# A change to a kernel

A Trainium2 kernel in raw Bass. Each change is traced through the code before it is run; then its result is given, and at the end why.

## The inputs

From the reference program:

~~~python
D_MODEL = 1024
BATCH = 1
SEQ = 512
DEPTH = 2
DEC_BATCH = 8
DEC_SEQ = 1
PAST_LEN = 4096
PAGE_SIZE = 128
N_MIXERS = 2
N_S5 = (DEPTH + 1) // 2
N_HG = DEPTH // 2
S5_GROUP = 16
S5_GROUPS = D_MODEL // S5_GROUP
S5_STATE = 64
S5_DT_MIN = 0.001
S5_DT_MAX = 0.1
HG_DK = 128
HG_HEADS = D_MODEL // HG_DK
HG_DV = D_MODEL // HG_HEADS
HG_WIDTH = HG_HEADS * HG_DK
HG_CHUNK = 64
N_MEM = 256
MEM_HEADS = 4
MEM_HD = D_MODEL // MEM_HEADS
FFN_DIM = 2816
EPS = 1e-6
kernel_name = "hybrid_s5_hgrn2_macaron_memxattn_step"
~~~

The reference program's inputs, by name, type and shape:

~~~text
x_prompt: float32 [1, 512, 1024]
x_sample: float32 [8, 1, 1024]
mem_prompt: float32 [1, 256, 1024]
state_s5_re: float32 [1, 8, 64, 64]
state_s5_im: float32 [1, 8, 64, 64]
state_hgrn: float32 [1, 8, 8, 128, 128]
cache_mem_k: float32 [2, 8, 256, 4, 256]
cache_mem_v: float32 [2, 8, 256, 4, 256]
ffn1_norm: float32 [2, 1024]
ffn1_w_in: float32 [2, 1024, 5632]
ffn1_w_out: float32 [2, 2816, 1024]
mix_norm: float32 [2, 1024]
xattn_norm: float32 [2, 1024]
mem_norm: float32 [2, 1024]
xattn_w_q: float32 [2, 1024, 1024]
xattn_w_kv: float32 [2, 1024, 2048]
xattn_w_o: float32 [2, 1024, 1024]
ffn2_norm: float32 [2, 1024]
ffn2_w_in: float32 [2, 1024, 5632]
ffn2_w_out: float32 [2, 2816, 1024]
s5_a_re: float32 [1, 64, 64]
s5_a_im: float32 [1, 64, 64]
s5_log_dt: float32 [1, 64]
s5_b_re: float32 [1, 64, 64, 16]
s5_b_im: float32 [1, 64, 64, 16]
s5_c_re: float32 [1, 64, 16, 64]
s5_c_im: float32 [1, 64, 16, 64]
s5_d: float32 [1, 64, 16]
s5_w_glu: float32 [1, 1024, 2048]
hg_w_in: float32 [1, 1024, 4096]
hg_lb_logits: float32 [2, 1024]
hg_norm: float32 [1, 128]
hg_w_out: float32 [1, 1024, 1024]
final_norm: float32 [1024]
~~~

## The kernel

This version passes the check below. Parts that the changes do not touch are left out, as marked.

~~~python
import math
import numpy as np
import concourse.bass as bass
from concourse import mybir
F32 = mybir.dt.float32
F32R = mybir.dt.float32r
I32 = mybir.dt.int32
ALU = mybir.AluOpType
ACT = mybir.ActivationFunctionType
AX = mybir.AxisListType
P = 128
D = 1024
KD = D // P
SEQ = 512
NS = 8
NT = SEQ + NS
HT = NT // 2
TF = SEQ // 2
TR = NT - TF
DEPTH = 2
FFN = 2816
FH = FFN // P // 2
# ... lines 23 to 37 left out
class Chain:
    def __init__(self, eng, sem):
        self.eng, self.sem, self.n, self.off = eng, sem, 0, 0
# ... lines 41 to 47 left out
    def done(self, turns):
# ... lines 49 to 53 left out
class Groups:
    def __init__(self, groups, filled, emptied, banks=4):
        self.groups, self.filled, self.emptied, self.banks = groups, filled, emptied, banks
    def before(self, q, engine):
        return sum(g[2] == engine for g in self.groups[:q])
# ... lines 59 to 71 left out
    def emptied_of(self, eng, what, a):
        q = self.at(what, a)
        eng.wait_ge(self.emptied[self.groups[q][2]], self.before(q + 1, self.groups[q][2]))
    def first(self, what):
        return next(q for q, g in enumerate(self.groups) if g[0] == what)
    def at(self, what, a):
        return next(q for q, g in enumerate(self.groups) if g[:2] == (what, a))
    def after(self, what):
        return 1 + max(q for q, g in enumerate(self.groups) if g[0] == what)
def streams():
    out = []
    for block, layer in BLOCKS:
        if block in ("ffn1", "ffn2"):
            for half in range(2):
                out += [(f"{block}_in{half}", layer, FH, KD), (f"{block}_out{half}", layer, 4, FH)]
        elif block == "s5":
            out += [("glu", layer, 8, KD)]
        elif block == "hgrn":
            out += [("hg_in", layer, 2 * HH, KD), ("hg_out", layer, 4, KD)]
# ... lines 91 to 93 left out
LAST = {"ffn1": "ffn1_out1", "ffn2": "ffn2_out1", "s5": "glu", "hgrn": "hg_out", "xattn": "xo"}
FIRST = {"ffn1": "ffn1_in0", "ffn2": "ffn2_in0", "hgrn": "hg_in", "xattn": "xq"}
def trunk_kernel(nc, i_, o_):
    ST = streams()
    first_pair, at_pair = {}, 0
    for name, layer, pairs, _ in ST:
# ... lines 100 to 104 left out
    norm_of = {(FIRST[b], l): r for r, (b, l) in enumerate(BLOCKS) if b in FIRST}
    norm_after = {(LAST[b], l): r + 1 for r, (b, l) in enumerate(BLOCKS)}
    split_norms = [r for r, (b, l) in enumerate(BLOCKS) if b in FIRST]
    gain_after = {k: r for k, r in norm_after.items() if r in split_norms}
    def at(name, shape, dtype, offset):
        return nc.alloc_sbuf_tensor_at(name, shape, dtype, offset=offset)
# ... lines 111 to 115 left out
    FRONT, REAR = TF * 4, 1152
    o_ah = off; off += 2 * KD * (FRONT + REAR)
    o_al = o_ah + KD * (FRONT + REAR)
    o_eps = off - (REAR - TR * 4)
    o_hid = off
    off += 2 * FH * (FRONT + REAR)
    CH = FH * P * 4
# ... lines 123 to 130 left out
    assert off <= nc.sbuf_usable_end, (off, nc.sbuf_usable_end)
    assert o_ah % 256 == 0 and o_hid % 256 == 0 and o_wh % 256 == 64 and o_wl % 256 == 64
    def split_tokens(name, kt, offset):
        step = kt * FRONT
        front = [at(f"{name}_front_{e}", [P, kt, TF], F32R, offset + e * step) for e in range(2)]
        offset += 2 * step
        rear = [at(f"{name}_rear_{e}", [P, kt, REAR // 4], F32R, offset + e * kt * REAR)[:, :, 0:TR] for e in range(2)]
        return tuple((front[e], rear[e]) for e in range(2))
    xT = at("xT", [P, KD, NT], F32, o_x)
    a_hi, a_lo = split_tokens("a", KD, o_ah)
    raw = at("raw", [P, 2, FH, P], F32, o_raw)
    w_hi = at("w_hi", [P, 2, FH, P], F32R, o_wh)
    w_lo8 = at("w_lo8", [P, 2, KD, P], F32R, o_wl)
    FREE_LOW = 2 * KD - FH
    w_lo11 = [at(f"w_lo11_{j}", [P, FH, P], F32R, o_wl + j * (2 * KD - FH) * P * 4) for j in range(2)]
    f_hi, f_lo = split_tokens("f", FH, o_hid)
# ... lines 147 to 152 stand in the diff
    eps = at("eps", [P, 2], F32, o_eps)
    spare = eps[:, 1:2]
    vec = at("vec", [P, NVEC], F32, o_const + 1024)
# ... lines 156 to 163 left out
    assert s == o_zeros
    kT = [at(f"kT{l}", [P, KD, NM], F32, o_kv + l * 16384) for l in range(DEPTH)]
    vM = [at(f"vM{l}", [P, 2, D], F32, o_kv + l * 16384 + 8192) for l in range(DEPTH)]
    xin = at("xin", [P, 4, D], F32, o_hid)
    xsin = at("xsin", [NS, D], F32, o_hid + 16384)
    vrows = at("vrows", [P, P], F32, o_hid + 28672)
    x_sum = at("x_sum", [P, 8], F32, o_hid + 29184)
    x_dev = at("x_dev", [P, 8], F32, o_hid + 29216)
    x_inv = at("x_inv", [P, 8], F32, o_hid + 29248)
    x_sq = [at(f"x_sq{u}", [P, D], F32, offset) for u, offset in enumerate(
        (o_tmp + 3 * TILE, o_tmp + 5 * TILE, o_tmp + TILE, o_hid + 20480, o_hid + 24576))]
    mT = at("mT", [P, KD, NM], F32, o_kv)
    min_ = at("min_", [P, 2, D], F32, o_kv + 8192)
# ... lines 177 to 190 left out
           for l in range(DEPTH)]
    kst = [[at(f"kst{l}{e}", [P, 2, P], F32, (o_wh + e * CH + rest, o_kv + 10240 + 1024 * e)[l]) for e in range(2)]
           for l in range(DEPTH)]
# ... lines 194 to 200 stand in the diff
           for q in range(7)] for l in range(DEPTH)]
    K_SLOT = [v if v < 12 else v - 4 for v in range(2 * NS)]
# ... lines 203 to 212 stand in the diff
    nmx = at("nmx", [P, 8, 2], F32, c); c += 64
# ... lines 214 to 220 stand in the diff
    hgK = [at(f"hgK{e}", [P, NT], F32, c + e * TILE) for e in range(2)]; c += 2 * TILE
    hgV = [at(f"hgV{e}", [P, NT], F32, c + e * TILE) for e in range(2)]; c += 2 * TILE
    hgG = [at(f"hgG{e}", [P, NT], F32, c + e * TILE) for e in range(2)]; c += 2 * TILE
# ... lines 224 to 233 left out
    assert c <= o_kv + 12288
    hS = at("hS", [P, NHC, P], F32, o_kv + 12288)
    lvl = [at(f"lvl{u}", [P, SEQ], F32, o_hid + KD * HTILE + 2048 * u) for u in range(len(LEVELS))]
    assert KD * HTILE + 2048 * len(LEVELS) <= FH * HTILE
    hO = at("hO", [P, KD, HTILE // 4], F32, o_hid + FH * HTILE)[:, :, 0:NT]
    c = o_hid + (FH + KD) * HTILE
# ... lines 240 to 242 left out
    assert c <= o_hid + 2 * FH * HTILE
# ... lines 244 to 249 left out
    assert c <= o_zeros + 512
    sX = at("sX", [UC, SG // 2, CS, SC], F32, o_hid)
    sY = at("sY", [YC, 4, CS, P], F32, o_hid)
    sFH = at("sFH", [P, 2, NJ, 1 + UC], F32, o_hid + 16384)
# ... lines 254 to 270 left out
    assert c <= o_s0 + 33408
# ... lines 272 to 283 left out
    assert c <= o_al
    rotR = at("rotR", [P, NJ // 2, 1 + UC], F32, o_ah)
    rotC = [at(f"rotC{h}", [P, NJ // 2, NC], F32, (o_al + 12288, o_hid + 37120)[h]) for h in range(2)]
    rotS = [at(f"rotS{h}", [P, NJ // 2, NC], F32, (o_tmp + 5 * TILE, o_hid + 41216)[h]) for h in range(2)]
# ... lines 288 to 294 left out
    u32 = at("u32", [P, KD, NT], F32, o_al)
# ... lines 296 to 303 left out
    yout = at("yout", [P, 4, D], F32, o_hid)
    ysout = at("ysout", [NS, D], F32, o_hid + 16384)
    lin = nc.alloc_psum_tensor("lin", [P, 2, 2, 512], F32)
    mis = nc.alloc_psum_tensor("mis", [P, 4, 512], F32)
    def lflat(j):
        return lin[:, j].rearrange("p a n -> p (a n)")[:, 512 - TF:512 + TR]
    def lpart(j, half):
        return lin[:, j, 1, 0:TR] if half else lin[:, j, 0, 512 - TF:512]
    COLS = (slice(0, TF), slice(TF, NT))
    def low_weights(n, j):
        return w_lo11[j][:] if ST[n][3] == FH else w_lo8[:, j]
# ... lines 315 to 318 left out
    def sem(name):
        return nc.alloc_semaphore(name)
# ... lines 321 to 330 left out
    squares_done = sem("squares_done")
    sums_done = sem("sums_done")
    root_done = sem("root_done")
# ... lines 334 to 339 stand in the diff
    s5_rows, s5_bin, s5_cin, s5_small = sem("s5_rows"), sem("s5_bin"), sem("s5_cin"), sem("s5_small")
    s5_sin, s5_phase, s5_square, s5_inverse = sem("s5_sin"), sem("s5_phase"), sem("s5_square"), sem("s5_inverse")
    s5_packed, row_scale = sem("s5_packed"), sem("row_scale")
# ... lines 343 to 354 left out
    for l in range(DEPTH):
        xa.append(dict(fill=sem(f"xa_fill{l}"), void={"dve": sem(f"xa_void_dve{l}"), "act": sem(f"xa_void_act{l}")},
                       max=sem(f"xa_max{l}"), prob=sem(f"xa_prob{l}"), pv=sem(f"xa_pv{l}"), o_hi=sem(f"xa_o_hi{l}")))
# ... lines 358 to 381 left out
    def weights(n, i, j):
        name, layer, _, kt = ST[n]
        if name[:3] == "ffn" and name[4:7] == "_in":
            half = int(name[7])
            w, c = i_[f"ffn{name[3]}_w_in"][layer], (i + half * FH) * P + j * FFN
        elif name[:3] == "ffn":
            half = int(name[8])
            w = i_[f"ffn{name[3]}_w_out"][layer][half * FH * P:(half + 1) * FH * P, :]
            c = (2 * i + j) * P
        elif name == "glu":
            return i * P, i_["s5_w_glu"][0].rearrange("(k p) (a n) -> p k a n", p=P, a=2)[:, :, 1 - j, :]
        elif name == "hg_in":
            w, c = i_["hg_w_in"][0], i // 2 * P + (2 + j if i % 2 else 1 - j) * D
        elif name == "hg_out":
# ... lines 396 to 403 left out
    def over_pairs(eng, n, body, hook=None):
        name, layer, pairs, _ = ST[n]
# ... lines 406 to 416 left out
    def chunk_after(n, j, last):
        if j == 0 or not last:
            return n
        return n + 1 if n + 1 < len(ST) and ST[n + 1][0] != "glu" else None
    def late_low(n, j, last):
        after = chunk_after(n, j, last)
        return after is not None and (ST[n][3] == FH or ST[after][3] == FH)
    LOW_PARTS = [n + 1 for n in range(len(ST) - 1) if ST[n][3] == FH and ST[n + 1][0] != "glu"]
    def hg_chunk(h, ahead):
        return number("hg_in", 1) if 2 * h + ahead < 2 * HH else number("hg_out", 1)
    def from_hidden(name):
        return FH if name[:3] == "ffn" and "_out" in name else KD if name in ("glu", "xo", "hg_out") else 0
    def hidden_before(n):
        return sum(from_hidden(s_[0]) for s_ in ST[:n])
    def number(name, layer=0):
        return next(n for n, s_ in enumerate(ST) if s_[:2] == (name, layer))
    def gate_base(n):
        per = {"ffn1_in0": FH, "ffn1_in1": FH, "ffn2_in0": FH, "ffn2_in1": FH, "hg_in": 2 * HH}
        return sum(per.get(s_[0], 0) for s_ in ST[:n])
# ... lines 436 to 448 left out
    KV_STEP = {("ffn1_in0", 1, i): i - 1 for i in range(1, FH)}
    KV_STEP.update({("ffn1_in1", 1, i): FH - 1 + i for i in range(KV - FH + 1)})
    LB_DIFF, LB_EXP, LB = (("ffn1_in1", 1, i) for i in (7, 8, 9))
    KV_OPEN, KV_CLOSE = ("ffn1_in0", 1, 0), ("ffn1_in1", 1, KV - FH + 1)
# ... lines 453 to 477 left out
    def rows_of(bank):
        return bank[:, 0:2 * P].rearrange("p (d h c) -> p h d c", d=2, h=MH)[:, :, :, 0:NS]
    XA_SCALE = 1.0 / math.sqrt(D // MH)
    made = []
    for h in range(HH + 2):
# ... lines 483 to 493 left out
        if 0 <= g < HH:
            made += [("D", (g, 0), "dve"), ("D", (g, 1), "dve"), ("B", (g, 0), "dve"), ("B", (g, 1), "dve")]
# ... lines 496 to 521 left out
    made += [("FU", q, "dve" if q % 2 else "act") for q in range(8)] + [("h0", 0, "dve")]
# ... lines 523 to 531 left out
        if u == 6:
            made += [("hs1", 0, "dve")]
    made += [("y", (7, e), "act") for e in range(2)]
# ... lines 535 to 540 stand in the diff
        if q + 1 == S5G.after("FU"):
            S5_ORDER += [("kv", c) for c in KV_AFTER[None]]
        if what == "Y" and a[1] == 1:
# ... lines 544 to 560 left out
    s5_norm = next((r for r, (b, l) in enumerate(BLOCKS) if b == "s5"), None)
    def times(eng, link, out_r, out_i, ar_, ai_, br_, bi_, tmp):
        link(eng.tensor_tensor(out_r, ar_, br_, ALU.mult))
        link(eng.tensor_tensor(tmp, ai_, bi_, ALU.mult))
        link(eng.tensor_tensor(out_r, out_r, tmp, ALU.subtract))
# ... lines 566 to 574 left out
    def table_part(eng, link, out, n, m, signs, j0, j1, tmp):
# ... lines 576 to 579 left out
        for e, sign in enumerate(signs):
# ... lines 581 to 584 left out
    with block:
        @block.sync
        def _(sp):
# ... lines 588 to 590 left out
            def keys(layer, f, b):
                v = NS * f + b
                sp.dma_start(kc[K_SLOT[v]][:], i_["cache_mem_k"][layer, b].rearrange("(t p) h d -> p t (h d)", p=P)
                             [:, :, f * (D // 2):(f + 1) * (D // 2)]).then_inc(keys_in[K_SLOT[v]], 16)
# ... lines 595 to 606 left out
            def caches(layer):
# ... lines 608 to 613 left out
                for b in range(4, NS):
                    G.emptied_of(sp, "B", (b - 4, 1))
                    keys(layer, 1, b)
                for b, last in ((5, 5), (6, 7)):
                    G.emptied_of(sp, "B", (last, 1))
# ... lines 619 to 621 left out
            def s5_parameters():
                sp.dma_start(min_[:], i_["mem_prompt"][0].rearrange("(t p) d -> p t d", p=P)).then_inc(mem_loaded, 16)
                for q, name in enumerate(("s5_a_re", "s5_a_im")):
# ... lines 625 to 646 left out
            def kv_load(l, c):
# ... lines 648 to 650 left out
                elif l == 0:
                    sp.wait_ge(lo_ready, 2 * first_pair["glu", 0] - 1 + c)
# ... lines 653 to 662 left out
            def s5_loads():
                sp.wait_ge(chunk_done, 2 * first_pair["ffn1_out1", 0])
                for part, name in enumerate(("state_s5_re", "state_s5_im")):
                    rows = i_[name][0].rearrange("b (j g) p -> (b j) (g p)", g=2)
                    for e in range(2):
                        sp.dma_start(hrow[:, part, e, :], rows[e * P:(e + 1) * P, :]).then_inc(s5_state_in, 16)
# ... lines 669 to 822 left out
        def _(pool):
# ... lines 824 to 844 left out
            def kv_low(l):
                for c in range(KV):
                    e, v = c % 2, KV * l + c
                    wait(pool, kv_lo, v)
                    if l == 0 and c == 0:
                        pool.wait_ge(chunk_done, 2 * first_pair["glu", 0])
                    pool.wait_ge(kv_hi, v + 1)
                    pool.tensor_tensor(kv_los[l][:, e, 0:KD, :], kv_raws[l][:, e, 0:KD, :],
                                       kv_his[l][:, e, 0:KD, :].bitcast(F32), ALU.subtract).then_inc(kv_lo, 1)
# ... lines 854 to 1086 left out
        def _(act):
            step = Chain(act, act_step)
            def split(p, j, n):
# ... lines 1090 to 1094 left out
                act.activation(w_hi[:, j, 0:kt, :], raw[:, j, 0:kt, :], ACT.Copy).then_inc(hi_ready, 1)
            def first_root():
# ... lines 1097 to 1110 left out
                act.activation(rstd[:, SEQ:NT], mis[:, 1, 0:NS], ACT.Copy).then_inc(root_done, 1)
            def root(r):
# ... lines 1113 to 1116 left out
                act.activation(two(t1[:]), mis[:, 0:2, 0:HT], ACT.Sqrt, bias=eps[:, 0:1],
                               scale=1.0 / D).then_inc(root_done, 1)
# ... lines 1119 to 1152 left out
            def kv_split(l, c):
# ... lines 1154 to 1157 left out
                else:
                    act.wait_ge(chunk_done, 2 * first_pair["ffn2_in0", 0] if l else 2 * first_pair["glu", 0] - 1 + c)
                act.activation(kv_his[l][:, e, 0:KD, :], kv_raws[l][:, e, 0:KD, :], ACT.Copy).then_inc(kv_hi, 1)
            def kv_evacuate(l, c):
# ... lines 1162 to 1168 left out
                act.activation(dst, kv_bank(c)[:, 0:NM], ACT.Copy).then_inc(kv_ev, 1)
            def kv_tokens(l, c):
# ... lines 1171 to 1173 left out
                if c < KD:
# ... lines 1175 to 1177 left out
                    act.activation(kst[l][e][:], src, ACT.Copy).then_inc(kv_ev2, 1)
# ... lines 1179 to 1183 left out
                act.activation(vM[l][:, :, m * P:(m + 1) * P], src, ACT.Copy).then_inc(kv_ev2, 1)
# ... lines 1185 to 1197 left out
            def prepare(first, end):
                G = S5P
                for q, (what, a, owner) in list(enumerate(G.groups))[first:end]:
# ... lines 1201 to 1204 left out
                    if what == "ms":
                        act.activation(m_sq[:], bank[:, 0:NM], ACT.Sqrt, bias=eps[:, 0:1], scale=1.0 / D)\
# ... lines 1207 to 1209 left out
                    elif what == "F":
                        act.activation(sTF[a // 8][:, a // 2 % 4, :, 2 * (a % 2):2 * (a % 2) + 2, :],
                                       bank.rearrange("p (j e n) -> p e j n", j=2, e=2), ACT.Copy)\
                            .then_inc(s5p_void["act"], 1)
                    else:
                        wait(act, s5_k_out, 16 * CS * a)
                        act.activation(sKst[:], bank[0:2 * SC, :].rearrange("p (j n) -> p j n", j=4), ACT.Copy)\
                            .then_inc(s5p_void["act"], 1)
            def memory(*at_):
                if at_ in MEM_SPLIT:
                    l, m0 = MEM_SPLIT[at_]
                    act.wait_ge(mem_normed, 2)
                    for m in range(m0, m0 + KD // 4):
                        g = V_MEM + KD * l + m
                        act.activation(mg_hi[l][:, m, :], mT[:, m, :], ACT.Copy, scale=vec[:, g:g + 1]).then_inc(mem_hi, 1)
# ... lines 1225 to 1240 left out
            def attend(layer, part):
                G, X = XAG[layer], xa[layer]
                for q in part:
                    what, a, owner = G.groups[q]
                    bank = xa_bank(q)
                    if what == "O":
                        h, e = a
# ... lines 1248 to 1257 stand in the diff
                    if what == "S":
                        h, e = a
                        act.wait_ge(X["max"], 2 * h + e + 1)
# ... lines 1261 to 1267 left out
                    elif what == "P":
# ... lines 1269 to 1272 left out
                        act.activation(pT[:, h % 2, :, 256 * e:256 * e + 256],
                                       bank.rearrange("p (m t) -> p m t", m=2), ACT.Copy).then_inc(X["void"]["act"], 1)
                    elif what == "W":
                        act.wait_ge(X["fill"], q + 1)
                        act.wait_ge(X["zeros"], layer + 1)
                        act.activation(pZ[:].rearrange("p t h b c -> p t h (b c)")[:, :, :, ::NS + 1],
                                       bank[:, 0:2 * NS * MH].rearrange("p (t b h) -> p t h b", t=2, h=MH), ACT.Copy)\
# ... lines 1280 to 1288 left out
            def s5():
                G, p0 = S5G, first_pair["ffn1_out1", 0]
                act.wait_ge(s5_rot, 1)
                for f in range(7):
# ... lines 1293 to 1295 left out
                    act.activation(z[:, :, 0:NC], xT[:, f, 0:SEQ].rearrange("p (n s) -> p s n", s=CS), ACT.Copy, scale=gain)
                    act.activation(z[:, 0, NC:YC], xT[:, f, SEQ:NT], ACT.Copy, scale=gain)
                    act.activation(z[:, CS - 1, YC:UC], xT[:, f, SEQ:NT], ACT.Copy, scale=gain).then_inc(s5_packed, 1)
                act.activation(spare, eps[:, 0:1], ACT.Sqrt)
                kv_split(0, 0)
                kv_split(0, 1)
                act.wait_ge(sums_done, s5_norm + 1)
                act.activation(rowN[:], mis[0:UC, 2, 0:CS * NC:NC], ACT.Sqrt, bias=eps[0:UC, 0:1], scale=1.0 / D)\
# ... lines 1304 to 1313 stand in the diff
                        if q == KV - 2:
                            act.wait_ge(kv_mm, KV - 1)
                            split(first_pair["glu", 0], 0, number("glu"))
# ... lines 1317 to 1322 left out
                    if what == "X":
# ... lines 1324 to 1326 left out
                        for u in range(4):
                            ins = act.activation(dst[:, u], src[:, u], ACT.Copy, scale=scale[:, u:u + 1])
# ... lines 1329 to 1339 left out
                    elif what == "y":
                        f, e = a
                        if e == 0:
                            act.activation(u32[:, f, SEQ:NT], bank[:, NC:YC], ACT.Gelu_apprx_tanh)
                        act.activation(u32[:, f, 0:SEQ].rearrange("p (n s) -> p n s", s=CS)[:, :, 4 * e:4 * e + 4],
# ... lines 1345 to 1351 stand in the diff
                        act.activation(spare, eps[:, 0:1], ACT.Gelu_apprx_tanh)
            def hg_in():
                G, x, p0 = HG, hidden_before(number("hg_out", 1)), first_pair["hg_in", 1]
                POOLS = 2 + len(LEVELS)
                for h in range(HH + 3):
# ... lines 1357 to 1361 left out
                    if 0 <= e < HH:
                        q = G.at("S", e)
                        act.wait_ge(hg["fill"], q + 1)
                        act.activation(sRow[:].rearrange("p a b -> p (a b)"), hg_bank(q)[:, 0:2 * P], ACT.Copy)\
                            .then_inc(hg["void_act"], 1)
                    if 0 <= g < HH:
                        for what, dst in (("V", vTok), ("K", kTok)):
                            q = G.at(what, g)
                            act.wait_ge(hg["fill"], q + 1)
                            act.activation(dst[:].rearrange("p a b -> p (a b)"), hg_bank(q), ACT.Copy)\
                                .then_inc(hg["void_act"], 1)
                    if h < HH:
# ... lines 1374 to 1380 left out
                        if h >= 2:
                            G.emptied_of(act, "B", (h - 2, 1))
# ... lines 1383 to 1386 left out
                    if 0 <= d < HH:
                        if d == HH - 1:
                            G.emptied_of(act, "R", (d, 0))
                            act.activation(h_hi[:, d, 0:TF], hO[:, d, 0:TF], ACT.Copy).then_inc(hg["front"], 1)
                        G.emptied_of(act, "R", (d, 1))
                        cols = slice(TF if d == HH - 1 else 0, NT)
                        act.activation(h_hi[:, d, cols], hO[:, d, cols], ACT.Copy).then_inc(h_hi_done, 1)
                    if 0 <= e < HH:
                        G.emptied_of(act, "T", e)
                        G.emptied_of(act, "O", (e, 1))
# ... lines 1397 to 1399 left out
                    if h < HH:
# ... lines 1401 to 1403 left out
                        act.activation(hgK[b][:], hgK[b][:], ACT.Copy, scale=lbv[:, 5, h:h + 1])
# ... lines 1405 to 1418 left out
                    if h < HH:
# ... lines 1420 to 1422 left out
                        if h >= 2:
                            G.emptied_of(act, "D", (h - 2, 1))
# ... lines 1425 to 1434 left out
                    if 0 <= g < HH:
                        act.wait_ge(rows_in[g % 2], 16 * (1 + g // 2 + 1))
                        for s_ in range(NS):
                            ins = act.activation(sS[g % 2][:, s_], sS[g % 2][:, s_], ACT.Copy, scale=fS[g % 2][:, s_:s_ + 1])
# ... lines 1439 to 1455 left out
            def stream(n):
                name, layer, pairs, kt = ST[n]
                r, after, g0 = norm_of.get((name, layer)), gain_after.get((name, layer)), gate_base(n)
                def body(p, i, first, last):
                    for j in range(2):
# ... lines 1461 to 1470 left out
                        elif is_in(name):
# ... lines 1472 to 1474 left out
                            ins.then_inc(h_hi_done, 1)
# ... lines 1476 to 1510 left out
            def last_gained(half):
                cols = COLS[half]
                act.wait_ge(used[1], ALL_PAIRS + half)
                act.activation(t2[:, cols], xT[:, KD - 1, cols], ACT.Square).then_inc(y_gained, 1)
# ... lines 1515 to 1529 left out
            act.activation(t1[:, 0:2], mis[:, 0, 0:2], ACT.Sqrt, bias=eps[:, 0:1], scale=1.0 / D).then_inc(root_done, 1)
# ... lines 1531 to 1536 left out
            act.activation(t1[0:NS, 4:5], mis[0:NS, 0, 4:5], ACT.Sqrt, bias=eps[0:NS, 0:1],
                           scale=1.0 / D).then_inc(root_done, 1)
# ... lines 1539 to 1542 left out
        def _(dve):
            step = Chain(dve, dve_step)
            def split(p, j, n):
# ... lines 1546 to 1549 left out
                dve.tensor_tensor(low_weights(n, j), raw[:, j, 0:kt, :], w_hi[:, j, 0:kt, :].bitcast(F32),
                                  ALU.subtract).then_inc(lo_ready, 1)
# ... lines 1552 to 1575 left out
            def first_lo(half, m):
                return dve.scalar_tensor_tensor(out=a_lo[half][:, m, :], in0=xT[:, m, COLS[half]],
                                                scalar=vec[:, NORM_ROW[0] + m:NORM_ROW[0] + m + 1],
                                                in1=a_hi[half][:, m, :].bitcast(F32), op0=ALU.mult, op1=ALU.subtract)
# ... lines 1580 to 1590 left out
            for m in range(FRONT_TILES):
                dve.tensor_scalar(a_hi[0][:, m, :], xT[:, m, 0:TF], vec[:, NORM_ROW[0] + m:NORM_ROW[0] + m + 1], None,
# ... lines 1593 to 1608 left out
            def attend(layer, part):
                G, X, link = XAG[layer], xa[layer], step.link
                if part[0] == XA_MAIN:
# ... lines 1612 to 1625 left out
                for q in part:
                    what, a, owner = G.groups[q]
                    bank = xa_bank(q)
                    for u in WEIGHTED.get((what, a), []):
                        weighted(u)
                    if what == "B":
# ... lines 1632 to 1635 left out
                        for t in range(2):
                            for g in range(2):
                                c = 4 * b + 2 * f + g
                                k_ = kc[K_SLOT[v]][:, t, g * NM:(g + 1) * NM]
# ... lines 1640 to 1658 left out
                    if owner != "dve":
                        continue
                    dve.wait_ge(X["fill"], q + 1)
# ... lines 1662 to 1673 stand in the diff
                for q, (what, a, owner) in list(enumerate(G.groups))[first:end]:
                    bank = mis[:, q % 4, :]
                    if owner != "dve":
# ... lines 1677 to 1702 left out
            def memory(*at_):
                if MEM_NORM.get(at_) == 0:
# ... lines 1705 to 1711 left out
                if at_ in MEM_SPLIT:
                    l, m0 = MEM_SPLIT[at_]
                    dve.wait_ge(mem_normed, 2)
                    for m in range(m0, m0 + KD // 4):
                        g = V_MEM + KD * l + m
                        dve.wait_ge(mem_hi, KD * l + m + 1)
                        dve.scalar_tensor_tensor(out=mg_lo[l][:, m, :], in0=mT[:, m, :], scalar=vec[:, g:g + 1],
                                                 in1=mg_hi[l][:, m, :].bitcast(F32), op0=ALU.mult,
                                                 op1=ALU.subtract).then_inc(mem_lo, 1)
            def s5():
# ... lines 1722 to 1724 left out
                dve.wait_ge(used[1], first_pair["glu", 0])
# ... lines 1726 to 1739 left out
                for q, (what, a, owner) in enumerate(G.groups):
# ... lines 1741 to 1748 left out
                    if (what, a) == ("Y", (7, 1)):
                        split(first_pair["glu", 0], 0, number("glu"))
# ... lines 1751 to 1759 left out
                    if what == "h0":
# ... lines 1761 to 1770 left out
                    elif what == "Y":
                        dst, src = y_out_of(a, bank)
                    dve.tensor_copy(dst, src).then_inc(s5_void["dve"], 1)
# ... lines 1774 to 1784 stand in the diff
                if half == 0:
                    G.all_emptied(dve, G.at("h0", 0) + 1)
                    link(dve.memset(sFH[:, :, :, 0], 0.0))
# ... lines 1788 to 1790 left out
                def turn(f, back):
# ... lines 1792 to 1797 left out
                    dve.tensor_tensor(x[:, 0], a[:, 0], b[:, 1], ALU.subtract if back else ALU.add)
                    link(dve.tensor_tensor(x[:, 1], a[:, 1], b[:, 0], ALU.add if back else ALU.subtract))
# ... lines 1800 to 1812 left out
            def sample_states():
# ... lines 1814 to 1816 left out
                for e in range(2):
                    link(dve.tensor_tensor(hs1[:, e], hs0[:, e], lam(0), ALU.mult))
                    link(dve.tensor_tensor(hst[:, e], hs0[:, 1 - e], lam(1), ALU.mult))
                    link(dve.tensor_tensor(hs1[:, e], hs1[:, e], hst[:, e], ALU.add if e else ALU.subtract))
# ... lines 1821 to 1823 left out
            def lower_bound_difference():
                l0, l1 = vec[:, V_LB:V_LB + HH], vec[:, V_LB + HH:V_LB + 2 * HH]
                step.link(dve.tensor_tensor(lbv[:, 4], l0, l1, ALU.max))
                step.link(dve.tensor_tensor(lbv[:, 0], l0, lbv[:, 4], ALU.subtract))
                dve.tensor_tensor(lbv[:, 1], l1, lbv[:, 4], ALU.subtract).then_inc(hg["lb_diff"], 1)
# ... lines 1829 to 1836 left out
            def hg_in():
                G, link, x, p0 = HG, step.link, hidden_before(number("hg_out", 1)), first_pair["hg_in", 1]
                g0, POOLS = gate_base(number("hg_in", 1)), 2 + len(LEVELS)
# ... lines 1840 to 1864 left out
                def states(g):
                    dve.wait_ge(hg["fill"], G.at("D", (g, 1)) + 1)
                    for n in range(NHC):
                        add = hg_bank(G.at("D", (g, n % 2)))[:, (n // 2) * P:(n // 2 + 1) * P]
# ... lines 1869 to 1878 left out
                def hidden_lo(d):
                    dve.wait_ge(h_hi_done, x + d + 1)
                    cols = slice(TF if d == HH - 1 else 0, NT)
                    dve.tensor_tensor(h_lo[:, d, cols], hO[:, d, cols], h_hi[:, d, cols].bitcast(F32), ALU.subtract)\
                        .then_inc(h_lo_done, 1)
                for h in range(HH + 3):
# ... lines 1885 to 1887 left out
                    if 0 <= d < HH:
                        for half in range(2):
                            q, cols = G.at("R", (d, half)), slice(half * HT, (half + 1) * HT)
# ... lines 1891 to 1941 left out
                    if h < HH:
                        for u, level in enumerate(LEVELS):
# ... lines 1944 to 1946 left out
                            dve.tensor_tensor(w[:, :, 0], edge, c[:, :, 0], ALU.subtract).then_inc(hg["decay"], 1)
# ... lines 1948 to 2000 left out
            def stream(n):
                name, layer, pairs, kt = ST[n]
                r, after, g0 = norm_of.get((name, layer)), gain_after.get((name, layer)), gate_base(n)
                h0 = hidden_before(n)
                def hidden_lo(i):
                    dve.wait_ge(h_hi_done, h0 + i + 1)
                    for out, high, cols in zip(f_lo, f_hi, COLS):
                        ins = dve.tensor_tensor(tile(out, i), t3[:, cols], tile(high, i).bitcast(F32), ALU.subtract)
                    ins.then_inc(h_lo_done, 1)
# ... lines 2010 to 2083 left out
            def last_tile(half):
                cols = COLS[half]
# ... lines 2086 to 2090 left out
                dve.tensor_tensor(acc[:, cols], acc[:, cols], t2[:, cols], ALU.add).then_inc(y_scale, 1)
# ... lines 2092 to 2111 left out
        def _(pe):
# ... lines 2113 to 2154 left out
            def kv_turn(l, c):
                v = KV * l + c
                pe.wait_ge(kv_ev, v + 1)
                for t in range(2):
                    cols = slice(t * P, (t + 1) * P)
# ... lines 2160 to 2297 left out
            def s5():
# ... lines 2299 to 2309 left out
                for kind, q in S5_ORDER:
# ... lines 2311 to 2316 left out
                    if q in (2, 4):
                        pe.wait_ge(used[q // 2 - 1], first_pair["glu", 0])
# ... lines 2319 to 2494 left out
            def hg_in(chunk):
                p0, x0 = first_pair["hg_in", 1], hidden_before(number("hg_out", 1))
                def projected(items):
                    p = first_pair["hg_out", 1]
                    for j, k in items:
# ... lines 2500 to 2502 left out
                        for half in range(2):
                            if k == KD - 1 and half == 0:
                                pe.wait_ge(hg["front"], 2)
                            else:
                                pe.wait_ge(h_lo_done, x0 + k + 1)
                            for u, (w, x) in enumerate(((w_hi, h_hi), (w_hi, h_lo), (w_lo8, h_hi))):
                                ins = pe.matmul(lpart(j, half), w[:, j, k, :], x[:, k, COLS[half]],
# ... lines 2510 to 2558 left out
                projected([(1, 5), (0, 6), (0, 7), (1, 6), (1, 7)])
                HG.all_emptied(pe, len(HG.groups))
            def stream(n):
                name, layer, pairs, kt = ST[n]
# ... lines 2563 to 2569 stand in the diff
                    x_done, x0 = h_lo_done, hidden_before(n)
                else:
                    r_in = next(norm_of[k_] for k_ in reversed([s_[:2] for s_ in ST[:n + 1]]) if k_ in norm_of)
                    x_done, x0 = a_lo_done, KD * split_norms.index(r_in)
                def first_chunks(j):
                    def product(j, w, x, half, start=False, stop=False):
                        for k in range(kt):
                            if x is x_hi and j == 0 and w is w_hi:
# ... lines 2578 to 2581 left out
                            if x is x_lo and j == 0:
# ... lines 2583 to 2590 left out
                    if j == 0:
                        pe.wait_ge(hi_ready, 1)
                        product(0, w_hi, x_hi, 0, start=True)
                        pe.wait_ge(lo_ready, 1)
                        product(0, w_lo8, x_hi, 0)
                        product(0, w_hi, x_hi, 1, start=True)
                        product(0, w_hi, x_lo, 0, stop=True)
                        product(0, w_lo8, x_hi, 1)
                        pe.wait_ge(hi_ready, 2)
                        pe.wait_ge(in_evac["dve"], 5)
                        for half in range(2):
                            product(1, w_hi, x_hi, half, start=True)
                        product(0, w_hi, x_lo, 1, stop=True).then_inc(chunk_done, 1)
                        return
                    for half in range(2):
                        product(1, w_hi, x_lo, half)
                    first_sums()
                    pe.wait_ge(lo_ready, 2)
                    for half in range(2):
                        ins = product(1, w_lo8, x_hi, half, stop=True)
                    ins.then_inc(chunk_done, 1)
                def chunk(p, j, first, low_last=False):
# ... lines 2613 to 2615 left out
                    def high_weights(half, u, ks, start):
                        for k in ks:
                            pe.matmul(lpart(j, half), high[:, k, :], (x_lo if u else x_hi)[half][:, k, :],
                                      start=start and u == 0 and k == 0, stop=False)
                    def low_weight_tiles(half, ks):
                        for k in ks:
                            ins = pe.matmul(lpart(j, half), low[:, k, :], x_hi[half][:, k, :], start=False, stop=k == kt - 1)
                        return ins
                    if first:
                        early = FREE_LOW if n in LOW_PARTS else kt - 2
# ... lines 2626 to 2632 stand in the diff
                            if len(ks) > 1:
                                if n in LOW_PARTS:
                                    pe.wait_ge(lo_part, LOW_PARTS.index(n) + 1)
# ... lines 2636 to 2650 left out
                    elif kt == FH:
# ... lines 2652 to 2667 left out
                def last_chunk(p):
# ... lines 2669 to 2671 left out
                    for half in range(2):
                        for u, x in enumerate((x_hi, x_lo)):
# ... lines 2674 to 2679 left out
                        for k in range(kt):
                            ins = pe.matmul(lpart(1, half), low[:, k, :], x_hi[half][:, k, :], start=False, stop=k == kt - 1)
                        ins.then_inc(chunk_done, 1)
                def body(p, i, first, last):
                    if name == "hg_out" and first:
                        return
                    for j in range(2):
# ... lines 2687 to 2693 left out
                        if name == "glu" and first and j == 0:
# ... lines 2695 to 2701 left out
            def rows_out(t, tiles):
                cols = P if t < 4 else NS
                for m in tiles:
                    pe.wait_ge(y_gained, m + 1 if m < KD - 1 else Y_FRONT if t < 2 else Y_REAR)
                    ins = pe.transpose(y_bank(t, m // 4)[0:cols, m % 4 * P:(m % 4 + 1) * P],
                                       yG[:, m, t * P:t * P + cols], ident[:])
                    if m % 4 == 3:
                        ins.then_inc(y_tr, 1)
            def token_sums(tiles):
                for t in tiles:
                    cols = slice(t * P, min((t + 1) * P, NT))
                    ins = pe.matmul(mis[0:cols.stop - cols.start, 0, t:t + 1], acc[:, cols], ones[:, 0:1],
# ... lines 2714 to 2762 left out
~~~

## The check

Each version is built for the chip and then run in the instruction-level simulator with its race detector on. The run must end, and the outputs must be finite and agree with the reference within bounds. A version can fail by a data race, a semaphore race, a deadlock, NaN or inf, wrong values, a read of memory that it has not written, or a refusal by the build. The simulator fills memory that was never written with NaN and refuses most reads of bytes that still belong to an earlier tile.

## Change 1, to the kernel above

~~~diff
--- before.py
+++ after.py
@@ -147,6 +147,14 @@
     HTILE = FRONT + REAR
     h_hi = at("h_hi", [P, KD, HTILE // 4], F32R, o_hid)[:, :, 0:NT]
     h_lo = at("h_lo", [P, KD, HTILE // 4], F32R, o_hid + FH * HTILE)[:, :, 0:NT]
+    o_lo = o_hid + (FH * HTILE + 255) // 256 * 256
+    assert o_lo + KD * HTILE <= o_hid + 2 * FH * HTILE
+    g_all = [at(f"g_all{e}", [P, KD * (FRONT + 2 * REAR) // 4], F32R, o) for e, o in enumerate((o_hid, o_lo))]
+    g_hi, g_lo = ((t[:, 0:KD * TF].rearrange("p (k n) -> p k n", k=KD),
+                   t[:, KD * TF:KD * HTILE // 4].rearrange("p (k n) -> p k n", k=KD)[:, :, 0:TR]) for t in g_all)
+    def token_pair(e, k):
+        step = (KD * FRONT + k * (REAR - FRONT)) // 4
+        return g_all[e][:, k * TF:k * TF + 2 * step].rearrange("p (a n) -> p a n", a=2)[:, :, 0:TF]
     ident = at("ident", [P, P], F32, o_const)
     ones = at("ones", [P, P], F32, o_const + 512)
     zeros = at("zeros", [P, P], F32, o_zeros)
@@ -194,7 +202,10 @@
     qT = at("qT", [P, KD, NT], F32, o_s0)
     pP = [at(f"pP{e}", [P, 2, 2, NM], F32, (o_tmp + 5 * TILE, o_ah + 16384)[e]) for e in range(2)]
     pT = at("pT", [P, 2, 2, SEQ], F32, o_ah + 24576)
-    kc = [at(f"kc{q}", [P, 2, D // 2], F32, o_hid + 2 * HTILE + 4096 * (q // 2) + (FH * HTILE if q % 2 else 0)) for q in range(8)]
+    o_key = KD * FRONT + 2 * REAR
+    kc = [at(f"kc{q}", [P, 2, D // 2], F32, (o_lo if q % 2 else o_hid) + (2 * FRONT if q < 2 else o_key + 4096 * (q // 2 - 1)))
+          for q in range(8)]
+    assert o_hid + o_key + 3 * 4096 <= o_lo and o_lo + o_key + 3 * 4096 <= o_hid + 2 * FH * HTILE
     kc += [at(f"kc{8 + q}", [P, 2, D // 2], F32, o_ah + 4096 * q) for q in range(4)]
     vc = [[at(f"vc{l}{q}", [P, 2, D], F32, (o_s0 + 16640, o_s0 + 24832, o_tmp + TILE, o_ah, o_ah + 8192,
                                             o_kv + 16384 * (1 - l), o_kv + 16384 * (1 - l) + 8192)[q])
@@ -203,10 +214,10 @@
     assert K_SLOT[NS:] == [8, 9, 10, 11] * 2
     V_SLOT = [0, 1, 2, 5, 6, 3, 4, 0]
     oS = at("oS", [P, NM], F32, o_ah + 20480)
-    c = o_hid + 2 * HTILE + 4 * 4096
+    c = o_hid + 2 * FRONT + 4096
     pZ = at("pZ", [P, 2, MH, NS, NS], F32, c); c += 2048
-    assert c <= o_hid + FH * HTILE
-    c += FH * HTILE - 2048
+    assert c <= o_hid + KD * FRONT
+    c = o_lo + 2 * FRONT + 4096
     sT = at("sT", [P, 2, NS * MH], F32, c); c += 256
     pS = at("pS", [NS * MH, NM], F32, c); c += 1024
     mx = at("mx", [P, 8, 2], F32, c); c += 64
@@ -214,7 +225,7 @@
     den = at("den", [P, 8, 2], F32, c); c += 64
     rden = at("rden", [P, 8, 2], F32, c); c += 64
     ssm = at("ssm", [NS * MH, 4], F32, c); c += 32
-    assert c <= o_hid + 2 * FH * HTILE
+    assert c <= o_lo + KD * FRONT
     c = o_s0
     hgF = at("hgF", [P, NT], F32, c); c += TILE
     hgQ = [at(f"hgQ{e}", [P, NT], F32, c + e * TILE) for e in range(2)]; c += 2 * TILE
@@ -334,6 +345,7 @@
     gate_out = sem("gate_out")
     h_hi_done = sem("h_hi_done")
     h_lo_done = sem("h_lo_done")
+    front_lo_done = sem("front_lo_done")
     dve_step, act_step, pool_step = sem("dve_step"), sem("act_step"), sem("pool_step")
     f_out = sem("f_out")
     gated = sem("gated")
@@ -535,6 +547,8 @@
     S5_BANKS = [0, 1, 2, 3, 4, 5, 7, 6] + [q % 6 for q in range(len(made) - 8)]
     S5G = Groups(made, s5_fill, s5_void, banks=S5_BANKS)
     KV_AFTER = {None: [0, 1, 2], 0: [3, 4], 1: [5, 6], 2: [7, 8], 3: [9, 10], 4: [11, 12], 5: [13], 6: [14], 7: []}
+    HIDDEN = [(0, 0, 6, 1), (0, 6, 7, 1), (1, 0, 3, 1), (0, 7, 8, 1), (1, 3, 6, 2), (1, 6, 8, 2)]
+    assert sum(part[3] for part in HIDDEN) == KD
     S5_ORDER = []
     for q, (what, a, _) in enumerate(made):
         S5_ORDER.append(("group", q))
@@ -1248,10 +1262,10 @@
                         act.wait_ge(X["fill"], q + 1)
                         if h:
                             G.emptied_of(act, "B", (NS - 1, 0))
-                        act.activation(h_hi[:, 2 * h + e, 0:SEQ], bank, ACT.Copy).then_inc(X["o_hi"], 1)
+                        act.activation(token_pair(0, 2 * h + e), bank.rearrange("p (a n) -> p a n", a=2), ACT.Copy).then_inc(X["o_hi"], 1)
                     if what == "V":
                         act.wait_ge(X["fill"], q + 1)
-                        act.activation(h_hi[:, 0:KD, SEQ:NT].rearrange("p (h d) b -> p h d b", d=2), rows_of(bank),
+                        act.activation(g_hi[1][:, :, SEQ - TF:TR].rearrange("p (h d) b -> p h d b", d=2), rows_of(bank),
                                        ACT.Copy).then_inc(h_hi_done, KD)
                     if owner != "act":
                         continue
@@ -1304,10 +1318,11 @@
                     .then_inc(root_done, 1)
                 act.wait_ge(s5_rot_out, 16 * 4)
                 act.wait_ge(row_scale, 1)
-                def hidden(tiles):
-                    for k in tiles:
-                        G.emptied_of(act, "y", (k, 1))
-                        act.activation(h_hi[:, k, :], u32[:, k, :], ACT.Copy).then_inc(h_hi_done, 1)
+                def hidden(parts):
+                    for half, first, end, inc in parts:
+                        G.emptied_of(act, "y", (end - 1, 1))
+                        act.activation(g_hi[half][:, first:end, :], u32[:, first:end, COLS[half]], ACT.Copy)\
+                            .then_inc(h_hi_done, inc)
                 for kind, q in S5_ORDER:
                     if kind == "kv":
                         kv_step(0, q)
@@ -1345,7 +1360,7 @@
                                        bank[:, 0:4 * YC].rearrange("p (t n) -> p n t", t=4)[:, 0:NC, :],
                                        ACT.Gelu_apprx_tanh).then_inc(s5_void["act"], 1)
                         if e:
-                            hidden({5: range(3), 6: range(3, 5), 7: range(5, KD)}.get(f, ()))
+                            hidden({5: HIDDEN[0:1], 6: HIDDEN[1:3], 7: HIDDEN[3:]}.get(f, ()))
                         continue
                     act.activation(dst, src, ACT.Copy).then_inc(s5_void["act"], 1)
                     if (what, a) == ("FU", 15):
@@ -1662,12 +1677,12 @@
                     if what == "O":
                         h, e = a
                         dve.wait_ge(X["o_hi"], 2 * h + e + 1)
-                        dve.tensor_tensor(h_lo[:, 2 * h + e, 0:SEQ], bank, h_hi[:, 2 * h + e, 0:SEQ].bitcast(F32),
-                                          ALU.subtract)\
+                        dve.tensor_tensor(token_pair(1, 2 * h + e), bank.rearrange("p (a n) -> p a n", a=2),
+                                          token_pair(0, 2 * h + e).bitcast(F32), ALU.subtract)\
                             .then_inc(h_lo_done if a == (MH - 1, 1) else X["void"]["dve"], 1)
                     elif what == "V":
                         dve.wait_ge(h_hi_done, hidden_before(number("xo", layer)) + KD)
-                        hi, lo = (t[:, 0:KD, SEQ:NT].rearrange("p (h d) b -> p h d b", d=2) for t in (h_hi, h_lo))
+                        hi, lo = (t[1][:, :, SEQ - TF:TR].rearrange("p (h d) b -> p h d b", d=2) for t in (g_hi, g_lo))
                         dve.tensor_tensor(lo, rows_of(bank), hi.bitcast(F32), ALU.subtract).then_inc(h_lo_done, KD - 1)
             def prepare(first, end):
                 G = S5P
@@ -1774,11 +1789,13 @@
                     if what == "hfin" or what == "hs1":
                         dve.wait_ge(s5_void["dve"], G.before(q + 1, "dve"))
                         dve.nop().then_inc(s5_fin, 1)
-                h0 = hidden_before(number("glu"))
-                for k in range(KD):
-                    dve.wait_ge(h_hi_done, h0 + k + 1)
-                    dve.tensor_tensor(h_lo[:, k, :], u32[:, k, :], h_hi[:, k, :].bitcast(F32), ALU.subtract)\
-                        .then_inc(h_lo_done, 1)
+                done = hidden_before(number("glu"))
+                for half, first, end, inc in HIDDEN:
+                    done += inc
+                    dve.wait_ge(h_hi_done, done)
+                    dve.tensor_tensor(g_lo[half][:, first:end, :], u32[:, first:end, COLS[half]],
+                                      g_hi[half][:, first:end, :].bitcast(F32), ALU.subtract)\
+                        .then_inc(h_lo_done if half else front_lo_done, end - first)
             def scan(half):
                 G, link = S5G, step.link
                 nj = NJ // 2
@@ -2563,7 +2580,7 @@
                 r = norm_of.get((name, layer))
                 hidden = from_hidden(name)
                 if hidden and kt == KD:
-                    x_hi, x_lo = (tuple(t[:, :, cols] for cols in COLS) for t in (h_hi, h_lo))
+                    x_hi, x_lo = (tuple(t[:, :, cols] for cols in COLS) for t in (h_hi, h_lo)) if name == "hg_out" else (g_hi, g_lo)
                 else:
                     x_hi, x_lo = (f_hi, f_lo) if hidden else (a_hi, a_lo)
                 if hidden:
@@ -2626,7 +2643,9 @@
                         for ks in (range(kt - 2), range(kt - 2, kt - 1), range(kt - 1, kt)):
                             for half in range(2):
                                 for k in ks:
-                                    if half == 0:
+                                    if name == "glu" and half == 0:
+                                        pe.wait_ge(front_lo_done, k + 1)
+                                    elif name == "glu" or half == 0:
                                         pe.wait_ge(x_done, x0 + k + 1)
                                     for u in range(2):
                                         high_weights(half, u, (k,), True)
~~~

### Trace

**Step 1. Hunks.**
- Layout: adds `o_lo`, `g_all`, the views `g_hi`/`g_lo` and `token_pair`.
- `kc`: eight key slots move.
- `pZ`, `sT`, `pS`, `mx`, `nmx`, `den`, `rden`, `ssm` move.
- A final assert bounds the second set.
- Semaphore `front_lo_done` is added.
- `HIDDEN` lists six parts.
- ACT `attend`: O and V write `token_pair(0, ..)` and `g_hi[1]`.
- ACT `hidden` goes by parts, called at y(5..7, 1).
- DVE `attend`: the low parts go to `g_lo`.
- DVE `s5` tail: six subtracts on two semaphores.
- PE `stream`: glu and xo read `g_hi`/`g_lo`; glu gets new waits.

**Step 2. Addresses.** FRONT = 1024, REAR = 1152, HTILE = 2176, FH = 11. FH·HTILE = 23936, rounded up to 24064 = `o_lo - o_hid`. 24064 + 17408 = 41472, below 47872. `g_all` holds 6656 elements. The front view is 8 × 256. The rear view is 2048:4352, which is 8 × 288, cut to TR = 264. For `token_pair`, k = 0 gives starts 0 and 2048. k = 3 gives 768 and 768 + 2144 = 2912 = 2048 + 3·288. k = 7 gives 1792 and 4064 = 2048 + 7·288, slice end 6336. Every rear start matches, and the step 2272 is a free-dimension step. The second `g_all` declares bytes up to 50688, past the hidden area, but its used views stop inside it. Shapes [P,2,256] match the rearranged bank. DVE takes one PSUM input and one SBUF input, which is legal.

**Step 3. Does `hidden` overwrite live S5 data?** `sY` is [YC, 4, CS, P]: with CS = 8 (two `4 * e` halves), four 4096-byte slots. If tile f uses slot f % 4, then y(5,1) frees bytes 0..8192, and part (0,0,6) writes 0..6144. At y(6,1) 0..12288 is free; the writes are 6144..7168 and 8192..11648. At y(7,1) all remaining parts go. `G.emptied_of(act, "y", (end - 1, 1))` asks for y 5, 6, 2, 7, 5, 7, all already evacuated by ACT. The slot indexing is left out, but the boundaries fit it.

**Step 4. Glu counts.** ACT increments `h_hi_done` by 1,1,1,1,2,2 = 8. DVE waits for running totals 1,2,3,4,6,8 in the same order. `front_lo_done` receives 6, 1, 1 = 8. `h_lo_done` receives 3, 3, 2 = 8. PE half 0 waits k + 1: k = 0 needs 1 and gets 6 (tiles 0..5 done); k = 6 needs 7; k = 7 needs 8. Half 1 waits `x0 + k + 1`: k = 0 sees 3, k = 5 sees 6, k = 7 sees 8. The last DVE part is a rear one, so the final `h_lo_done` also follows all front parts on the strict FIFO of DVE. There is one glu, so starting `front_lo_done` at zero is right. Both increments come from one engine, so no ambiguous wait appears.

**Step 5. Key slots.** Slots 0 and 1 cover 2048..6144 (front tiles 2..5). Slots 2, 4, 6 cover 10496..22784, rear tile 2 onward. O(0,0) and O(0,1) write front 0..2048 and rear 8192..10496, disjoint from the keys, so the missing B wait at h = 0 does no harm. From h = 1, `G.emptied_of(act, "B", (NS - 1, 0))` precedes. Some of the load waits in `caches` are left out.

**Step 6. Where does `pZ` now lie?** Its start is 2048 + 4096 = 6144 and its end 8192: front tiles 6 and 7 of `g_hi`. Formerly it stood at 4352 + 16384 = 20736, beyond all eight hidden tiles (17408). Its two t halves are 1024 bytes each, so t = 0 is exactly front tile 6. The write is at O(3,0): `act.activation(token_pair(0, 2 * h + e), ...)`, after `act.wait_ge(X["fill"], q + 1)` and B. Neither says the `pZ` readers have ended unless V's products come before that fill.

**Step 7. Is V filled before O(3,0)?** The group table is left out, but the counts constrain it. DVE increments `h_lo_done` by KD - 1 = 7 at V and by 1 at O(3,1); O(3,0) increments `void["dve"]`. PE xo waits `x0 + k + 1`: k = 6 passes at 7, so tile 6, written by DVE at O(3,0), must be complete when V's increment arrives. k = 0 passes at 1, so the sample columns must be there too, hence V before O(3,1). The consistent order is O(3,0), V, O(3,1). V and O(3,1) also leave the void count alone, which fits them being the last dve groups.

**Step 8. Consequence.** `pZ` is filled at W, and its natural consumer is the V accumulation over the sample values. With PE filling O(3,0) before V, ACT can copy O(3,0) into 6144..7168 as soon as that fill arrives, while PE still reads `pZ[:, 0]` for V. TensorE and ACT are separate streams, ordered only by semaphores, and no printed wait separates these two. The tile 7 copy at O(3,1) comes after V's fill and is harmless. One escape exists: PE could issue all V products before O(3,0) and only signal later. Those lines are left out.

**Step 9. The twin region.** `sT` is at `o_lo`+6144, `pS` at 6400..7424, then the statistics, all below 8192. DVE writes tile 6 low at 6144..7168, over `sT` and most of `pS`; both should be spent once W is made. Statistics lie under tile 7, written at O(3,1), after the last probabilities. This side looks sound.

**Step 10. Early zeroing of `pZ`.** ACT waits `X["zeros"]`, so another engine clears `pZ` in each layer. The old place lay outside `g_hi` and outside `h_hi` of hg_out; the new bytes are read by glu, and as `h_hi` tiles 2 and 3 by hg_out. The wait ahead of that memset is left out and unchanged, so nothing is concluded, but it is a second exposure.

**Step 11. V samples.** `g_hi[1][:, :, 256:264]` gives [P,8,8], rearranged to h, d, b, matching `rows_of`. Only hg_out keeps `h_hi`/`h_lo`, matching its unchanged writers.

**Step 12. Weighing.** The glu bookkeeping and address arithmetic hold. The weak place is `pZ` under front tile 6, where the increments 7 and 1 imply V after O(3,0) and no added wait covers the overwrite. The forecast is a data race between ACT's O(3,0) copy and PE's reads of `pZ`, with wrong sample rows as a later effect. The unseen PE order leaves real room for a pass.

Verdict before the run: it fails with a data race (chance of passing: 42 in 100).

### Result

The version passed the check. It also gave the right result on a Trainium2 chip.

## Why change 1 passed

A near version read memory that it had not written, or went out of bounds:

~~~text
RuntimeError: Attempt to read data for sbuf tensor g_front_0_65 (id: 22) accessed memory that's potentially conflicting with
  - g_pair_0_0_69 (line 110, 
~~~

From that version to this one:

~~~diff
--- before.py
+++ after.py
@@ -150,8 +150,10 @@
     o_lo = o_hid + (FH * HTILE + 255) // 256 * 256
     assert o_lo + KD * HTILE <= o_hid + 2 * FH * HTILE
-    g_hi, g_lo = ((at(f"g_front_{e}", [P, KD, TF], F32R, o),
-                   at(f"g_rear_{e}", [P, KD, REAR // 4], F32R, o + KD * FRONT)[:, :, 0:TR]) for e, o in enumerate((o_hid, o_lo)))
-    g_pair = [[at(f"g_pair_{e}_{k}", [P, 2, (KD * FRONT + k * (REAR - FRONT)) // 4], F32R, o + k * FRONT)[:, :, 0:TF]
-               for k in range(KD)] for e, o in enumerate((o_hid, o_lo))]
+    g_all = [at(f"g_all{e}", [P, KD * (FRONT + 2 * REAR) // 4], F32R, o) for e, o in enumerate((o_hid, o_lo))]
+    g_hi, g_lo = ((t[:, 0:KD * TF].rearrange("p (k n) -> p k n", k=KD),
+                   t[:, KD * TF:KD * HTILE // 4].rearrange("p (k n) -> p k n", k=KD)[:, :, 0:TR]) for t in g_all)
+    def token_pair(e, k):
+        step = (KD * FRONT + k * (REAR - FRONT)) // 4
+        return g_all[e][:, k * TF:k * TF + 2 * step].rearrange("p (a n) -> p a n", a=2)[:, :, 0:TF]
     ident = at("ident", [P, P], F32, o_const)
     ones = at("ones", [P, P], F32, o_const + 512)
@@ -1261,5 +1263,5 @@
                         if h:
                             G.emptied_of(act, "B", (NS - 1, 0))
-                        act.activation(g_pair[0][2 * h + e], bank.rearrange("p (a n) -> p a n", a=2), ACT.Copy).then_inc(X["o_hi"], 1)
+                        act.activation(token_pair(0, 2 * h + e), bank.rearrange("p (a n) -> p a n", a=2), ACT.Copy).then_inc(X["o_hi"], 1)
                     if what == "V":
                         act.wait_ge(X["fill"], q + 1)
@@ -1676,6 +1678,6 @@
                         h, e = a
                         dve.wait_ge(X["o_hi"], 2 * h + e + 1)
-                        dve.tensor_tensor(g_pair[1][2 * h + e], bank.rearrange("p (a n) -> p a n", a=2),
-                                          g_pair[0][2 * h + e].bitcast(F32), ALU.subtract)\
+                        dve.tensor_tensor(token_pair(1, 2 * h + e), bank.rearrange("p (a n) -> p a n", a=2),
+                                          token_pair(0, 2 * h + e).bitcast(F32), ALU.subtract)\
                             .then_inc(h_lo_done if a == (MH - 1, 1) else X["void"]["dve"], 1)
                     elif what == "V":
~~~

`token_pair` and `g_hi`/`g_lo` must name the same bytes through one allocation. ACT writes a whole attention tile with `token_pair(0, 2 * h + e)`, and PE reads it through `x_hi = g_hi`. Both are now views of `g_all[e]`, so the reader finds its bytes written under its own tensor.

The addresses agree too. With KD = 8 and TF = 256, tile 7 starts at elements 1792 and 1792 + 2272 = 4064, and 2048 + 7·288 = 4064. The slice ends at 6336 of 6656 elements. The step stays in the free dimension, as the Trainium skill's SBUF page requires.

The near version allocated `g_front_{e}`, `g_rear_{e}` and one `g_pair_{e}_{k}` per tile over the same bytes. Its message reports a read of `g_front_0_65` conflicting with `g_pair_0_0_69`: tile 0's high half, written as a pair and read as front. The reader is likely PE's xo product; the message does not name it. The rule, that most reads of bytes last held by another tensor are refused, comes from the message and the stated check. The near version's bytes are the same, so a chip would likely not be harmed (not run).

Glu's counts also hold: 6, 1, 1 against `k + 1` for the front, and 3, 3, 2 for the rear.

The trace in hindsight. Step 8 went wrong. It forecast that ACT copies O(3,0) "while PE still reads `pZ[:, 0]` for V". The overlap is real: `pZ` occupies 6144..8192, and front tile 6 starts at 6144. The race, however, was built on step 7's inferred group order. Even with that order, PE may issue V's products before the O(3,0) matmul whose fill ACT awaits; step 8 named this escape and still ranked the race first. The printed lines show the overlap but prove no unordered pair. The run reported no race on these bytes; which wait or order protects them is not printed.

Step 2 checked addresses, shapes and operand kinds, but never asked under which tensor name the bytes are written and read. `for t in g_all` and `return g_all[e][...]` answer that before any run.

Step 3 left out that rear tile 7 occupies 16256..17408 and so lies over `sFH`, which starts at 16384. ACT copies it, together with rear tile 6, only after `G.emptied_of(act, "y", (end - 1, 1))` with end = 8, the last y group. The second exposure in step 10, the zeroing of `pZ`, produced no failure either.

To carry over. When a change gives one buffer two layouts, check that the writer's and reader's views come from the same allocation as well as the same addresses. An overlap of two buffers is a race only once an unordered pair of accesses is shown.
